# A change to a kernel

A Trainium2 kernel in Tile. Each change is traced through the code before it is run; then its result is given, and at the end why.

## The inputs

From the reference program:

~~~python
D_MODEL = 1024
BATCH = 1
SEQ = 256
DEPTH = 2
GRID_W = 64
CTX_LEN = 256
HEAD_DIM = 64
ATTN_WIDTH = D_MODEL // 2
N_HEADS = ATTN_WIDTH // HEAD_DIM
N_KV_HEADS = N_HEADS // 4
GQA_GROUP = N_HEADS // N_KV_HEADS
KV_WIDTH = N_KV_HEADS * HEAD_DIM
ROPE_PAIRS = HEAD_DIM // 4
ROPE_THETA = 10000.0
Q_BLOCK = 128
ATTN_SCALE = HEAD_DIM ** -0.5
LRU_WIDTH = D_MODEL // 4
LRU_BLOCKS = 4
LRU_BLOCK = LRU_WIDTH // LRU_BLOCKS
LRU_CONV_W = 4
LRU_PAD = (2, 1)
LRU_C = 8.0
SC_WIDTH = D_MODEL // 4
SC_CONV_W = 3
SC_PAD = (1, 1)
MIX_WIDTH = ATTN_WIDTH + LRU_WIDTH + SC_WIDTH
IN_WIDTH = ATTN_WIDTH + 2 * KV_WIDTH + 2 * LRU_WIDTH + 3 * SC_WIDTH
D_FF = (8 * D_MODEL // 3 + 127) // 128 * 128
N_MOD = 9
EPS = 1e-6
kernel_name = 'hymba_style_diffusion_hybrid_block'
_drawn_inputs = setup_inputs
def setup_inputs(seed: int = 0) -> dict:
    key = jax.random.key(seed)
    ks = jax.random.split(key, 24)
    f32 = jnp.float32
    def nrm(k, shape, scale):
        return jax.random.normal(k, shape, f32) * scale
    a_pow = jax.random.uniform(ks[18], (DEPTH, 2, LRU_WIDTH), f32, 0.9, 0.999)
    a_base = a_pow ** (1.0 / LRU_C)
    return {
        'x': nrm(ks[0], (BATCH, SEQ, D_MODEL), 1.0),
        'c': nrm(ks[1], (BATCH, D_MODEL), 1.0),
        'ctx': nrm(ks[2], (BATCH, CTX_LEN, D_MODEL), 1.0),
        'c_ctx': nrm(ks[3], (D_MODEL,), 1.0),
        'w_mod': nrm(ks[4], (DEPTH, D_MODEL, N_MOD * D_MODEL), 0.5 * D_MODEL ** -0.5),
        'b_mod': nrm(ks[5], (DEPTH, N_MOD * D_MODEL), 0.02),
        'norm_g': 1.0 + nrm(ks[6], (DEPTH, 3, D_MODEL), 0.02),
        'w_ffn_in': nrm(ks[7], (DEPTH, 2, D_MODEL, 2 * D_FF), D_MODEL ** -0.5),
        'w_ffn_out': nrm(ks[8], (DEPTH, 2, D_FF, D_MODEL), D_FF ** -0.5),
        'w_in': nrm(ks[9], (DEPTH, D_MODEL, IN_WIDTH), D_MODEL ** -0.5),
        'q_norm_g': 1.0 + nrm(ks[10], (DEPTH, HEAD_DIM), 0.02),
        'k_norm_g': 1.0 + nrm(ks[11], (DEPTH, HEAD_DIM), 0.02),
        'lru_conv_w': nrm(ks[12], (DEPTH, LRU_CONV_W, LRU_WIDTH), LRU_CONV_W ** -0.5),
        'lru_conv_b': nrm(ks[13], (DEPTH, LRU_WIDTH), 0.02),
        'lru_wa': nrm(ks[14], (DEPTH, 2, LRU_BLOCKS, LRU_BLOCK, LRU_BLOCK), LRU_BLOCK ** -0.5),
        'lru_ba': nrm(ks[15], (DEPTH, 2, LRU_WIDTH), 0.02),
        'lru_wx': nrm(ks[16], (DEPTH, 2, LRU_BLOCKS, LRU_BLOCK, LRU_BLOCK), LRU_BLOCK ** -0.5),
        'lru_bx': nrm(ks[17], (DEPTH, 2, LRU_WIDTH), 0.02),
        'lru_lambda': jnp.log(a_base) - jnp.log1p(-a_base),
        'sc_conv_w': nrm(ks[19], (DEPTH, SC_CONV_W, SC_WIDTH), SC_CONV_W ** -0.5),
        'sc_conv_b': nrm(ks[20], (DEPTH, SC_WIDTH), 0.02),
        'grp_norm_g': 1.0 + nrm(ks[21], (DEPTH, MIX_WIDTH), 0.02),
        'w_out': nrm(ks[22], (DEPTH, MIX_WIDTH, D_MODEL), MIX_WIDTH ** -0.5),
        'final_norm_g': 1.0 + nrm(ks[23], (D_MODEL,), 0.02),
    }
def setup_inputs(seed=0):
    import zlib
    import numpy as np
    out = dict(_drawn_inputs(seed))
    spreads = {}
    factors = {'norm_g': 4.97,
     'q_norm_g': 8.0,
     'k_norm_g': 8.0,
     'lru_conv_b': 3.232,
     'lru_ba': 23.888,
     'lru_bx': 8.0,
     'sc_conv_b': 64.0,
     'grp_norm_g': 5.916,
     'final_norm_g': 8.427}
    for name, (base, spread) in spreads.items():
        noise = np.random.default_rng([zlib.crc32(name.encode()), seed]).standard_normal(out[name].shape)
        drawn = base * np.exp(spread * noise) if base else spread * noise
        out[name] = __import__('jax').numpy.asarray(drawn.astype(out[name].dtype))
    for name, factor in factors.items():
        out[name] = (out[name] * factor).astype(out[name].dtype)
    return out
~~~

## The kernel

This version passes the check below. Parts that the changes do not touch are left out, as marked.

~~~python
from contextlib import ExitStack
import numpy as np
import concourse.bass as bass
import concourse.tile as tile
from concourse import mybir
from concourse._compat import with_exitstack
F32 = mybir.dt.float32
F32R = mybir.dt.float32r
BF16 = mybir.dt.bfloat16
AF = mybir.ActivationFunctionType
OP = mybir.AluOpType
AX = mybir.AxisListType
DEPTH, D, KD, SEQ, CTX = 2, 1024, 8, 256, 256
NT = SEQ + CTX
DFF, MF, HALF = 2816, 22, 11
HD, NH, NKV = 64, 8, 2
EPS = 1e-6
NEG = -0.5
CS, XS = (0, CTX), (CTX, NT)
RAWB, NTP, NF = 4, 49, 3
P_BMOD, P_NG, P_GRP, P_FIN = 0, 144, 192, 208
P_LCW, P_LCB, P_SCW, P_SCB = 216, 232, 236, 248
P_BA, P_BX, P_LAM, NPAR = 252, 260, 268, 276
def spread(ws, ms, skip=0):
    out, done = list(ws[:skip]), 0
    ws = ws[skip:]
    for i, w in enumerate(ws):
        out.append(w)
        want = (i + 1) * len(ms) // len(ws)
        out += ms[done:want]
        done = want
    return out
def mods(l, *which):
    return [("m", l, m, t) for m in which for t in range(8)]
def ffn_units(l, f):
    u = []
    for hf in range(2):
        for m in range(hf * HALF, (hf + 1) * HALF):
            u += [("wi", l, f, m, 0), ("wi", l, f, m, 1)]
        u += [("wo", l, f, hf, i) for i in range(HALF)]
    return u
def mix_units(l):
    u = [("mi", l, c) for c in (768, 896, 1024, 1152)]
    u += [("kv", l, i) for i in range(2)] + [("q", l, i) for i in range(4)]
    u += [("mi", l, c) for c in (1536, 1792, 1280, 1664, 1920, 1408)]
    u += [("mo", l, p, m) for p in range(2) for m in range(4)]
    return u
HEAD0 = 8
def plan():
    first = [("m", 0, m, t) for t in range(8) for m in (1, 0)]
    p = spread(ffn_units(0, 0), mods(0, 2, 3, 4, 5, 6, 7), HEAD0 + 2)
    p = first[:2] + p[:HEAD0] + first[2:] + p[HEAD0:]
    p += mix_units(0)
    p += spread(ffn_units(0, 1), mods(0, 8) + mods(1, 0, 1, 2, 3, 4), 6)
    p += spread(ffn_units(1, 0), mods(1, 5, 6, 7, 8), 6)
    p += mix_units(1)
    p += ffn_units(1, 1)
    return p
@with_exitstack
def hybrid_block_kernel(ctx: ExitStack, tc, wpk, xin, pp, cc, qkg, rope, lruw, ident, out):
    nc = tc.nc
    PLAN = plan()
    WPOS = [i for i, u in enumerate(PLAN) if u[0] != "m"]
    const = ctx.enter_context(tc.tile_pool(name="const", bufs=1))
    wp = ctx.enter_context(tc.tile_pool(name="wp", bufs=5))
    tp = ctx.enter_context(tc.tile_pool(name="tp", bufs=NTP))
    psum = ctx.enter_context(tc.tile_pool(name="psum", bufs=8, space=bass.MemoryType.PSUM))
    act, vec = nc.scalar.activation, nc.vector
    stt, tt, ts = vec.scalar_tensor_tensor, vec.tensor_tensor, vec.tensor_scalar
    def f(ap):
        return ap.bitcast(F32)
    def bank():
        t = psum.tile([128, 512], F32, tag="p", name="ps")
        return t
    def T(dt=F32, name="t"):
        t = tp.tile([128, 512], dt, tag="t", name=name)
        return t
    def split(hi, lo, src):
        act(hi, src, AF.Copy)
        tt(lo, src, f(hi), OP.subtract)
    def raw4(name):
        r = wp.tile([128, 1024], F32, tag="raw", name=name, bufs=RAWB + 3)
        return r
    raws = {}
    nxt_dma = [0]
    def dma_to(i):
        while nxt_dma[0] <= min(i, len(PLAN) - 1):
            j = nxt_dma[0]
            r = raw4("raw")
            nc.sync.dma_start(r, wpk[j])
            raws[j] = r
            nxt_dma[0] += 1
    CB = {}
    def load_cb():
        for v in range(2):
            CB[v] = raw4("cb")
            nc.sync.dma_start(CB[v], cc[v].partition_broadcast(128))
            act(CB[v], CB[v], AF.Silu)
    xT = const.tile([128, KD, NT], F32)
    pps = const.tile([128, NPAR], F32)
    load_cb()
    nc.scalar.dma_start(xT[:, 0:4], xin[:, 0:4])
    nc.scalar.dma_start(xT[:, 4:8], xin[:, 4:8])
    nc.scalar.dma_start(pps, pp)
    dma_to(RAWB - 1)
    idf = const.tile([128, 128], F32)
    nc.scalar.dma_start(idf, ident)
    qkb = const.tile([128, DEPTH, 2, HD], F32)
    nc.scalar.dma_start(qkb, qkg.partition_broadcast(128))
    rp = const.tile([128, 2, 2, HD], F32)
    nc.scalar.dma_start(rp, rope)
    idr = const.tile([128, 128], F32R)
    act(idr, idf, AF.Copy)
    eps = const.tile([128, 1], F32)
    vec.memset(eps, EPS)
    tiny = const.tile([128, 1], F32)
    vec.memset(tiny, 1e-30)
    ones = {}
    for n in (1024, 512, 256):
        t = const.tile([128, 128], F32, name=f"ones{n}")
        vec.memset(t, 1.0 / n)
        ones[n] = t
    vp = const.tile([128, 4, NKV, 2, 192], F32R, name="vp")
    modT = const.tile([128, DEPTH, 72, 2], F32)
    ngn = const.tile([128, DEPTH, 3, 8], F32)
    ts(ngn, pps[:, P_NG:P_NG + 48].rearrange("p (l n k) -> p l n k", l=2, n=3), NEG, None, op0=OP.mult)
    grn = const.tile([128, DEPTH, 8], F32)
    ts(grn, pps[:, P_GRP:P_GRP + 16].rearrange("p (l k) -> p l k", l=2), NEG, None, op0=OP.mult)
    fin = const.tile([128, 8], F32)
    ts(fin, pps[:, P_FIN:P_FIN + 8], NEG, None, op0=OP.mult)
    sph = const.tile([128, 8], F32)
    hb = const.tile([128, 16], F32)
    def lru_consts():
        lam = pps[:, P_LAM:P_LAM + 8]
        e_, s_, s2, q_, m_ = (const.tile([128, 8], F32, name=f"spt{i}") for i in range(5))
        act(e_, lam, AF.Abs)
        act(e_, e_, AF.Exp, scale=-1.0)
        ts(s_, e_, 2.0, None, op0=OP.add)
        vec.reciprocal(s_, s_)
        tt(s_, s_, e_, OP.mult)
        tt(s2, s_, s_, OP.mult)
        ts(q_, s2, 1.0 / 17, 1.0 / 15, op0=OP.mult, op1=OP.add)
        for n in (13, 11, 9, 7, 5, 3, 1):
            tt(q_, q_, s2, OP.mult)
            ts(q_, q_, 1.0 / n, None, op0=OP.add)
        tt(q_, q_, s_, OP.mult)
        ts(m_, lam, -1.0, 0.0, op0=OP.mult, op1=OP.max)
        stt(sph, q_, 2.0, m_, op0=OP.mult, op1=OP.add)
        ts(sph, sph, -4.0, None, op0=OP.mult)
        ts(hb, pps[:, P_BA:P_BA + 16], 0.5, None, op0=OP.mult)
    def rope_tables(l):
        r = T(name="rt").rearrange("p (a b c d) -> p a b c d", a=2, b=2, c=2)
        for s in range(2):
            g = qkb[:, l, s, :]
            gv = g.rearrange("p (a h i) -> p a h i", a=2, h=2)
            for j in range(2):
                tt(r[:, 0, s, j, :], rp[:, 0, j, :], g, OP.mult)
                for h in range(2):
                    dst = r[:, 1, s, j, :].rearrange("p (a h i) -> p a h i", a=2, h=2)
                    src = rp[:, 1, j, :].rearrange("p (a h i) -> p a h i", a=2, h=2)
                    tt(dst[:, :, h], src[:, :, h], gv[:, :, 1 - h], OP.mult)
        return r
    def mod_col(l, m, t, v):
        return modT[:, l, m * 8 + t, v:v + 1]
    def mod_unit(l, m, t, raw):
        for v in range(2):
            junk = tp.tile([128, 1024], BF16, tag="t", name="junk")
            stt(junk, raw, 1.0, CB[v], op0=OP.mult, op1=OP.mult, accum_out=mod_col(l, m, t, v))
        if l == 0 and m < 2:
            ks = slice(t, t + 1)
        elif t == 7:
            ks = slice(0, 8)
        else:
            return
        n = ks.stop - ks.start
        mv = modT[:, l, m * 8 + ks.start:m * 8 + ks.stop, :]
        c = P_BMOD + l * 72 + m * 8
        b = pps[:, c + ks.start:c + ks.stop]
        tt(mv, mv, b[:, :, None].to_broadcast([128, n, 2]), OP.add)
        if m in (1, 4, 7):
            g = ngn[:, l, m // 3, ks]
            stt(mv, mv, 1.0, g[:, :, None].to_broadcast([128, n, 2]), op0=OP.add, op1=OP.mult)
        elif m in (2, 8):
            ts(mv, mv, 0.5, None, op0=OP.mult)
    ready = {}
    nxt = [0]
    def advance(i):
        while nxt[0] <= min(i, len(PLAN) - 1):
            j = nxt[0]
            u = PLAN[j]
            r = raws.pop(j)
            if u[0] == "m":
                mod_unit(u[1], u[2], u[3], r)
            elif j < WPOS[HEAD0]:
                parts = [(T(F32R, "w0h"), T(F32R, "w0l")) for _ in range(2)]
                for p, (hi, lo) in enumerate(parts):
                    split(hi, lo, r[:, p * 512:(p + 1) * 512])
                ready[j] = [tuple(x[:, i * 128:(i + 1) * 128] for x in p) for p in parts for i in range(4)]
            else:
                hi = wp.tile([128, 1024], F32R, tag="hi", name="hi")
                lo = wp.tile([128, 1024], F32R, tag="lo", name="lo")
                split(hi, lo, r)
                if u[0] in ("kv", "q"):
                    ready[j] = (hi, lo)
                else:
                    ready[j] = [(hi[:, i * 128:(i + 1) * 128], lo[:, i * 128:(i + 1) * 128]) for i in range(8)]
            nxt[0] += 1
            dma_to(j + RAWB)
    nw = [0]
    def get(key, ahead=2):
        n = nw[0]
        assert PLAN[WPOS[n]] == key, (PLAN[WPOS[n]], key)
        advance(WPOS[min(n + ahead, len(WPOS) - 1)])
        nw[0] += 1
        return ready.pop(WPOS[n])
    def mm3(ps, w, x, first, last):
        (wh, wl), (xh, xl) = w, x
        nc.tensor.matmul(ps, wh, xh, start=first, stop=False)
        nc.tensor.matmul(ps, wh, xl, start=False, stop=False)
        nc.tensor.matmul(ps, wl, xh, start=False, stop=last)
    def vof(cols):
        return [(s, v) for s, v in ((CS, 0), (XS, 1)) if cols[0] <= s[0] and s[1] <= cols[1]]
    class Ssq:
        def __init__(self, n, late=0):
            self.left, self.late = {}, late
            self.n = n
            self.acc = T(name="acc")
            self.loose = {}
        def add(self, src, cols):
            a, b = cols
            i = self.left.get(cols, 0)
            if i == 0:
                for c, v in list(self.left.items()):
                    if c[0] <= a and b <= c[1]:
                        i = v
            self.left[cols] = i + 1
            if i == 0:
                act(self.acc[:, a:b], src, AF.Square)
                return
            sq = T(name="sq")
            act(sq[:, a:b], src, AF.Square)
            if i >= self.n - self.late:
                self.loose.setdefault(cols, []).append(sq)
            else:
                tt(self.acc[:, a:b], self.acc[:, a:b], sq[:, a:b], OP.add)
        def sums(self, cols):
            out = [self.acc]
            for c, v in self.loose.items():
                if c[0] <= cols[0] and cols[1] <= c[1]:
                    out += v
            return out
    def rstd_m2(ssq, n, cols):
        a, b = cols
        st = bank()
        parts = ssq.sums(cols)
        for i, x in enumerate(parts):
            nc.tensor.matmul(st[:, a:b], ones[n], x[:, a:b], start=i == 0, stop=i == len(parts) - 1)
        r0, r1 = T(name="r0"), T(name="r1")
        act(r1[:, a:b], st[:, a:b], AF.Ln, bias=eps)
        act(r0[:, a:b], r1[:, a:b], AF.Exp, scale=-0.5)
        tt(r1[:, a:b], r0[:, a:b], r0[:, a:b], OP.mult)
        stt(r1[:, a:b], st[:, a:b], EPS, r1[:, a:b], op0=OP.add, op1=OP.mult)
        stt(r0[:, a:b], r1[:, a:b], -3.0, r0[:, a:b], op0=OP.add, op1=OP.mult)
        return r0
    FULL, PARTS = (0, NT), [CS, XS]
    LNEXP = "natural_log_exp_and_others"
    ACC = {}
    class Ada:
        def __init__(self, l, n):
            self.l, self.n = l, n
            self.h = [(T(F32R, "hh"), T(F32R, "hl")) for _ in range(KD)]
            self.rs = {}
        def stat(self, cols):
            rs = rstd_m2(ACC[0], D, cols)
            for s, v in vof(cols):
                self.rs[v] = rs
        def make(self, k, cols):
            l, n = self.l, self.n
            hh, hl = self.h[k]
            t = T(name="ht")
            for (a, b), v in vof(cols):
                stt(t[:, a:b], xT[:, k, a:b], mod_col(l, 3 * n + 1, k, v), self.rs[v][:, a:b], op0=OP.mult, op1=OP.mult)
                act(hh[:, a:b], t[:, a:b], AF.Identity, bias=mod_col(l, 3 * n, k, v))
                stt(hl[:, a:b], t[:, a:b], mod_col(l, 3 * n, k, v), f(hh[:, a:b]), op0=OP.add, op1=OP.subtract)
        def at(self, k, cols):
            return [x[:, cols[0]:cols[1]] for x in self.h[k]]
    def residual(l, m, k, ps, cols):
        for (a, b), v in vof(cols):
            stt(xT[:, k, a:b], ps[:, a:b], mod_col(l, m, k, v), xT[:, k, a:b], op0=OP.mult, op1=OP.add)
    def square(k, cols):
        ACC[0].add(xT[:, k, cols[0]:cols[1]], cols)
    def head(h, units, parts, hook=None):
        for cols in parts:
            h.stat(cols)
        ps = [bank() for _ in units]
        for cols in parts:
            a, b = cols
            for k in range(KD):
                if hook:
                    hook(k)
                h.make(k, cols)
                for i, (u, need) in enumerate(units):
                    if cols[0] < need:
                        continue
                    mm3(ps[i][:, a:b], u[k], h.at(k, cols), k == 0, k == KD - 1)
        return ps
    def ffn(l, w, cols, parts, nh, hook=None):
        a, b = cols
        n = 0 if w == 0 else 2
        h = Ada(l, n)
        last_silu = None
        for hf in range(2):
            g = []
            for i in range(HALF):
                m = hf * HALF + i
                if hf == 0 and i < nh:
                    if i == 0:
                        us = [(get(("wi", l, w, j // 2, j % 2), 0 if hook else 2), 0) for j in range(2 * nh)]
                        hps = head(h, us, parts, hook)
                    pg, pu = hps[2 * i], hps[2 * i + 1]
                else:
                    pg, pu = bank(), bank()
                    for s, p in enumerate((pg, pu)):
                        u = get(("wi", l, w, m, s))
                        for k in range(KD):
                            mm3(p[:, a:b], u[k], h.at(k, cols), k == 0, k == KD - 1)
                gf = T(name="gf")
                last_silu = act(gf[:, a:b], pg[:, a:b], AF.Silu).ins
                tt(gf[:, a:b], gf[:, a:b], pu[:, a:b], OP.mult)
                gh, gl = T(F32R, "gh"), T(F32R, "gl")
                split(gh[:, a:b], gl[:, a:b], gf[:, a:b])
                g.append((gh, gl))
            if hf == 1:
                with tc.issue_after(last_silu):
                    nc.scalar.preload_act_table_set(LNEXP)
                ACC[0] = Ssq(8, 2 if cols == FULL else 1)
            tiles = []
            nu = 0
            if hf == 0 or cols != FULL:
                passes = [(range(8), [cols])]
            else:
                passes = [(range(6), [cols]), (range(6, 8), PARTS)]
            for mos, cps in passes:
                for cp in cps:
                    for mo in mos:
                        po = bank()
                        for k in range(HALF):
                            while mo * HALF + k >= len(tiles):
                                tiles += get(("wo", l, w, hf, nu))
                                nu += 1
                            gk = [x[:, cp[0]:cp[1]] for x in g[k]]
                            mm3(po[:, cp[0]:cp[1]], tiles[mo * HALF + k], gk, k == 0, k == HALF - 1)
                        residual(l, 3 * n + 2, mo, po, cp)
                        if hf == 1:
                            square(mo, cp)
    def mixer(l, last):
        oc = XS if last else (0, NT)
        a0 = oc[0]
        ns = 1 if last else 2
        qt0 = 2 if last else 0
        parts = [CS, XS]
        def sv(t):
            return t.rearrange("p (s c) -> p s c", s=2)
        def par(c):
            return pps[:, c:c + 1]
        h = Ada(l, 1)
        lw = raw4("lw")
        nc.sync.dma_start(lw, lruw[l].rearrange("p a b -> p (a b)"))
        us = [(get(("mi", l, c)), 0 if c < 1024 else a0) for c in (768, 896, 1024, 1152)]
        hps = head(h, us, parts)
        ucs, gels = [], []
        for ct in range(2):
            up = tp.tile([128, 2, 260], F32, tag="up", name="up", bufs=2)
# ... lines 374 to 383 left out
        for ct in range(2):
# ... lines 385 to 387 left out
            act(gel, pg, AF.Square)
            ts(gel, gel, 0.044715, 1.0, op0=OP.mult, op1=OP.add)
            tt(gel, gel, pg, OP.mult)
            tanhs.append(act(gel, gel, AF.Tanh, scale=0.7978845608028654).ins)
            stt(gel, gel, 1.0, pg, op0=OP.add, op1=OP.mult)
            gels.append(gel)
        pk = [bank() for _ in range(4)]
        for i in range(2):
            u = [x.rearrange("p (k c) -> p k c", k=4) for x in get(("kv", l, i))]
            for k in range(4):
                for t in range(4):
                    kk = 4 * i + k
                    mm3(pk[t][:, 0:256], h.at(kk, (t * 128, t * 128 + 128)), (u[0][:, k], u[1][:, k]), kk == 0, kk == 7)
        krow = T(name="krow").rearrange("p (t d) -> p t d", t=4)
        for t in range(4):
            act(krow[:, t, :], pk[t][:, 0:128], AF.Copy)
            v = vp[:, t, :, 0, 64:128]
            src = pk[t][:, 128:256].rearrange("p (s d) -> p s d", s=2)
            act(v, src, AF.Copy)
            tt(vp[:, t, :, 1, 64:128], src, f(v), OP.subtract)
        hsum = []
        for ct in range(2):
            hd = []
            uc = ucs[ct]
            for d in range(2):
                th = []
                for z in range(2):
                    ps = bank()
                    c = d * 4 + z * 2 + ct
                    nc.tensor.matmul(ps, lw[:, c * 128:(c + 1) * 128], uc, start=True, stop=True)
# ... lines 418 to 423 left out
                tl = T(name="tl")
                act(tl, th[0], AF.Tanh, scale=spc, bias=spc)
                tanhs.append(act(th[0], th[0], AF.Exp, scale=spc, bias=spc).ins)
                a2 = T(name="a2")
                act(a2, th[0], AF.Square)
                stt(a2, a2, 1.0, tl, op0=OP.add, op1=OP.mult)
                hd.append((th, tl, a2))
            hsum.append(hd)
        with ExitStack() as es:
            for t in tanhs:
                es.enter_context(tc.issue_after(t))
            nc.scalar.preload_act_table_set(LNEXP)
            for ct in range(2):
                for d in range(2):
                    a2 = hsum[ct][d][2]
                    act(a2, a2, AF.Ln, scale=-0.25, bias=tiny)
                    act(a2, a2, AF.Exp, scale=0.5)
        for ct in range(2):
            uc = ucs[ct]
# ... lines 443 to 454 left out
            stt(uc[:, a0:], uc[:, a0:], 0.5, gels[ct], op0=OP.mult, op1=OP.mult)
        pq = {t: bank() for t in range(qt0, 4)}
        for i in range(4):
            u = [x.rearrange("p (k c) -> p k c", k=2) for x in get(("q", l, i))]
            for k in range(2):
                for t in range(qt0, 4):
                    kk = 2 * i + k
                    mm3(pq[t], h.at(kk, (t * 128, t * 128 + 128)), (u[0][:, k], u[1][:, k]), kk == 0, kk == 7)
        def head_rstd(sq, shape, scale):
            r, x, y = (const.tile(shape, F32, tag=f"hr{shape[2]}{i}", name="hr") for i in range(3))
            vec.tensor_reduce(r, sq, axis=AX.X, op=OP.add)
            ts(r, r, 1.0 / HD, EPS, op0=OP.mult, op1=OP.add)
            with ExitStack() as es:
                for t in tanhs:
                    es.enter_context(tc.issue_after(t))
                act(x, r, AF.Ln)
                act(x, x, AF.Exp, scale=-0.5)
            tt(y, x, x, OP.mult)
            tt(y, y, r, OP.mult)
            ts(y, y, -0.5, 1.5, op0=OP.mult, op1=OP.add)
            stt(r, y, scale, x, op0=OP.mult, op1=OP.mult)
            return r
        def rotate(ps, rs, n, s, t):
            w = n * 64
            qn = T(name="qn")[:, 0:w].rearrange("p (h d) -> p h d", d=64)
            tt(qn, ps.rearrange("p (h d) -> p h d", d=64), rs[:, :, None].to_broadcast([128, n, 64]), OP.mult)
            o = T(name="qo")[:, 0:w].rearrange("p (h d) -> p h d", d=64)
            if t < 2:
                tt(o, qn, qkb[:, l, s, :][:, None, :].to_broadcast([128, n, 64]), OP.mult)
                return o
            q2 = T(name="q2")[:, 0:w].rearrange("p (h d) -> p h d", d=64)
            tt(o, qn, rt[:, 0, s, t - 2, :][:, None, :].to_broadcast([128, n, 64]), OP.mult)
            qv = qn.rearrange("p h (a z i) -> p h a z i", a=2, z=2)
            q2v = q2.rearrange("p h (a z i) -> p h a z i", a=2, z=2)
            rv = rt[:, 1, s, t - 2, :].rearrange("p (a z i) -> p a z i", a=2, z=2)
            for z in range(2):
                tt(q2v[:, :, :, z], qv[:, :, :, 1 - z], rv[:, None, :, z].to_broadcast([128, n, 2, 16]), OP.mult)
            tt(o, o, q2, OP.add)
            return o
# ... lines 494 to 496 left out
        sq = T(name="sq").rearrange("p (t d) -> p t d", t=4)
        act(sq, krow, AF.Square)
        ks = head_rstd(sq.rearrange("p t (h d) -> p t h d", d=64), [128, 4, 2], 1.0)
# ... lines 500 to 503 left out
        for kv in range(NKV):
            for z in range(2):
                ps = bank()
                for t in range(4):
                    nc.tensor.transpose(ps[:, t * 128:(t + 1) * 128].bitcast(F32R),
                                        kr[t][:, kv, z].rearrange("p a d -> p (a d)"), idr)
                kt = T(F32R, "kT")
                act(kt, ps, AF.Copy)
                kT.append(kt)
        qr = {}
        for t in range(qt0, 4):
            sq = T(name="sq")
            act(sq, pq[t], AF.Square)
            qs = head_rstd(sq.rearrange("p (o h d) -> p o h d", o=1, d=64), [128, 1, 8], float(HD) ** -0.5)
            o = rotate(pq[t], qs[:, 0], NH, 0, t)
            for hf in range(2):
                rr = T(F32R, "qr").rearrange("p (h z d) -> p h z d", h=4, z=2)
                split(rr[:, :, 0], rr[:, :, 1], o[:, hf * 4:hf * 4 + 4])
                qr[t, hf] = rr
        def proj(c):
            u = get(("mi", l, c))
            ps = bank()
            for k in range(KD):
                mm3(ps[:, a0:], u[k], h.at(k, oc), k == 0, k == KD - 1)
            return ps
        sc, scs = [], {}
        def sc_step(ct, i):
# ... lines 531 to 534 left out
            elif i == 1:
                pss = proj(1792 + 128 * ct)
                pd = tp.tile([128, 2, 260], F32, tag="up", name="pd", bufs=2)
# ... lines 538 to 560 left out
        mg = [(T(F32R, "mh"), T(F32R, "ml")) for _ in range(KD)]
        def softmax(s, hd):
            kv = hd // 4
            P = []
            for g in ([(0, 1)] if s == 0 else [(2,), (3,)]):
                n = len(g)
                w = 512 // n
                nb = const.tile([128, 2], F32, tag="nb", name="nb", bufs=8)[:, 0:n]
                sm = const.tile([128, 2], F32, tag="sm", name="sm", bufs=8)[:, 0:n]
                p, ps = T(name="P"), bank()
                for j, t in enumerate(g):
                    for z in range(2):
                        nc.tensor.matmul(ps[:, j * w:(j + 1) * w], qT[hd][:, t * 128:(t + 1) * 128],
                                         kT[2 * kv + z][:, 0:w], start=z == 0, stop=z == 1)
                vec.tensor_reduce(nb, ps.rearrange("p (j c) -> p j c", j=n), axis=AX.X, op=OP.max, negate=True)
                for j in range(n):
                    act(p[:, j * w:(j + 1) * w], ps[:, j * w:(j + 1) * w], AF.Exp, bias=nb[:, j:j + 1],
                        accum_out=sm[:, j:j + 1])
                vec.reciprocal(sm, sm)
                for j in range(n):
                    pj = p[:, j * w:(j + 1) * w]
                    ts(pj, pj, sm[:, j:j + 1], None, op0=OP.mult)
                    P.append(pj)
            return P
        outs = {0: [], 1: []}
        ssq = {}
        pts = {}
        def values(s, hd, P):
            cols = parts[s]
            nk = 2 if s == 0 else 4
            hp, e, kv = hd // 2, hd % 2, hd // 4
            for k0 in range(0, nk, 2):
# ... lines 593 to 624 left out
        def merge(ts_, n, k0):
            q = Ssq(2, 1)
            for p in ts_:
                q.add(p[:, a0:], oc)
            rs = rstd_m2(q, n, oc)
            for i, p in enumerate(ts_):
                k = k0 + i
                stt(p[:, a0:], p[:, a0:], grn[:, l, k:k + 1], rs[:, a0:], op0=OP.mult, op1=OP.mult)
                split(mg[k][0][:, a0:], mg[k][1][:, a0:], p[:, a0:])
        wos = {}
        def out_part(m):
            if m % 2 == 0:
                wos[0] = get(("mo", l, 0, m // 2))
            ps = bank()
            for k in range(4):
                mm3(ps[:, a0:], wos[0][4 * (m % 2) + k], [x[:, a0:] for x in mg[4 + k]], k == 0, k == 3)
            residual(l, 5, m, ps, oc)
# ... lines 642 to 647 left out
        for i, it in enumerate(items):
            P = nxt_p
            if i + 1 < len(items):
                nxt_p = softmax(*items[i + 1])
            values(*it, P)
            want = (i + 1) * len(fill) // len(items)
            for x in fill[done:want]:
                x()
            done = want
        ACC[0] = Ssq(8, 2)
        u = [get(("mo", l, 1, i)) for i in range(4)]
        for cols in parts[1 if last else 0:]:
            a, b = cols
            for m in range(8):
                ps = bank()
                for k in range(4):
                    mm3(ps[:, a:b], u[m // 2][4 * (m % 2) + k], [x[:, a:b] for x in mg[k]], k == 0, k == 3)
                residual(l, 5, m, ps, cols)
                square(m, cols)
    vp_zero = const.tile([128, 64], F32)
    vec.memset(vp_zero, 0.0)
    for z in (0, 128):
        act(vp[:, :, :, :, z:z + 64].rearrange("p a b c d -> p (a b c) d"),
            vp_zero[:, None, :].to_broadcast([128, 16, 64]), AF.Copy)
    ACC[0] = Ssq(8, 7)
    nc.scalar.preload_act_table_set(LNEXP)
    for k in range(KD):
        square(k, FULL)
    ffn(0, 0, FULL, [FULL], HEAD0 // 2, lambda k: advance(PLAN.index(("m", 0, 0, k))))
    lru_consts()
    mixer(0, False)
    load_cb()
    ffn(0, 1, FULL, PARTS, 2)
    ffn(1, 0, FULL, PARTS, 2)
    mixer(1, True)
    ffn(1, 1, XS, [XS], 2)
    rs = rstd_m2(ACC[0], D, XS)
    for k in range(KD):
        y = T(name="y")
        stt(y[:, 256:], xT[:, k, 256:], fin[:, k:k + 1], rs[:, 256:], op0=OP.mult, op1=OP.mult)
        nc.sync.dma_start(out[:, k, :], y[:, 256:])
def _pack(i):
    f32 = np.float32
    wi, wo, win, wout, wmod = (np.asarray(i[n]) for n in ("w_ffn_in", "w_ffn_out", "w_in", "w_out", "w_mod"))
    P = plan()
    wpk = np.empty((len(P), 128, 1024), f32)
    def kt(a):
        return a.reshape(-1, 128, a.shape[1]).transpose(1, 0, 2)
    for j, u in enumerate(P):
        l = u[1]
        if u[0] == "m":
            c = u[2] * 1024 + u[3] * 128
            wpk[j] = wmod[l][:, c:c + 128].T
        elif u[0] == "wi":
            c = u[4] * DFF + u[3] * 128
            wpk[j].reshape(128, 8, 128)[:] = kt(wi[l, u[2]][:, c:c + 128])
        elif u[0] == "wo":
            for t in range(8):
                mo, k = divmod(u[4] * 8 + t, HALF)
                k += u[3] * HALF
                wpk[j][:, t * 128:(t + 1) * 128] = wo[l, u[2]][k * 128:(k + 1) * 128, mo * 128:(mo + 1) * 128]
# ... lines 709 to 718 left out
    def feat(a):
        a = np.asarray(a)
        return a.reshape(-1, 128).T
    pp = np.concatenate([feat(i[n]) for n in (
        "b_mod", "norm_g", "grp_norm_g", "final_norm_g", "lru_conv_w", "lru_conv_b",
        "sc_conv_w", "sc_conv_b", "lru_ba", "lru_bx", "lru_lambda")], axis=1)
    x = np.concatenate([np.asarray(i["ctx"])[0], np.asarray(i["x"])[0]], axis=0)
    xin = np.ascontiguousarray(x.T.reshape(8, 128, NT).transpose(1, 0, 2))
    cc = np.stack([np.asarray(i["c_ctx"]), np.asarray(i["c"])[0]])
    qkg = np.stack([np.asarray(i["q_norm_g"]), np.asarray(i["k_norm_g"])], axis=1)
    lw = np.zeros((DEPTH, 128, 8, 128), f32)
    wa, wx = np.asarray(i["lru_wa"]), np.asarray(i["lru_wx"])
    for l in range(DEPTH):
        for d in range(2):
            for z, w in enumerate((wa, wx)):
                for ct in range(2):
                    for s in range(2):
# ... lines 736 to 738 left out
    c = np.tile(np.arange(64), rows).astype(f32)
    inv = (f32(10000.0) ** (-np.arange(16, dtype=f32) / f32(16))).astype(f32)
    ang = np.stack([r[:, None] * inv, c[:, None] * inv], axis=1)
    cos, sin = np.cos(ang), np.sin(ang)
    ct_ = np.stack([cos, cos], axis=2).reshape(SEQ, HD)
    st_ = np.stack([-sin, sin], axis=2).reshape(SEQ, HD)
    rope = np.stack([ct_, st_]).reshape(2, 2, 128, HD).transpose(2, 0, 1, 3).astype(f32)
    return dict(wpk=wpk, xin=xin, pp=pp, cc=cc, qkg=qkg, rope=rope, lruw=lw, ident=np.eye(128, dtype=f32))
def kernel(**inputs):
    import concourse.bacc as _bacc
    import concourse.tile as _tile
    from concourse.bass_utils import run_bass_kernel_spmd as _run
    nc = _bacc.Bacc("TRN2", target_bir_lowering=False, num_devices=1)
    arrays, args = {}, []
    for name, a in _pack(inputs).items():
        a = np.ascontiguousarray(a)
        arrays[f"in_{name}_dram"] = a
        args.append(nc.dram_tensor(f"in_{name}_dram", a.shape, mybir.dt.from_np(a.dtype), kind="ExternalInput").ap())
    args.append(nc.dram_tensor("out_0_dram", (128, KD, SEQ), F32, kind="ExternalOutput").ap())
    with _tile.TileContext(nc) as tc:
        hybrid_block_kernel(tc, *args)
    r = _run(nc, [arrays], core_ids=[0])
    y = np.asarray(r.results[0]["out_0_dram"])
    return np.ascontiguousarray(y.transpose(2, 1, 0).reshape(1, SEQ, D))
~~~

## The check

Each version is built for the chip and then run in the instruction-level simulator with its race detector on. The run must end, and the outputs must be finite and agree with the reference within bounds. A version can fail by a data race, a semaphore race, a deadlock, NaN or inf, wrong values, a read of memory that it has not written, or a refusal by the build. The simulator fills memory that was never written with NaN and refuses most reads of bytes that still belong to an earlier tile. Tile gives a tile its slot at its first write; tiles of one tag take their slots in the order in which the code first writes them, while other ready work may be reordered; a deadlock over slots is found when the kernel is built.

## Change 1, to the kernel above

~~~diff
--- before.py
+++ after.py
@@ -17,7 +17,7 @@
 EPS = 1e-6
 NEG = -0.5
 CS, XS = (0, CTX), (CTX, NT)
-RAWB, NTP, NF = 4, 49, 3
+RAWB, NTP, NF, HSTAT, ACTN = 4, 48, 5, 4, 1
 P_BMOD, P_NG, P_GRP, P_FIN = 0, 144, 192, 208
 P_LCW, P_LCB, P_SCW, P_SCB = 216, 232, 236, 248
 P_BA, P_BX, P_LAM, NPAR = 252, 260, 268, 276
@@ -45,11 +45,12 @@
     u += [("mi", l, c) for c in (1536, 1792, 1280, 1664, 1920, 1408)]
     u += [("mo", l, p, m) for p in range(2) for m in range(4)]
     return u
-HEAD0 = 8
+HEAD0 = 6
+KORD = (4, 5, 6, 7, 0, 1, 2, 3)
 def plan():
-    first = [("m", 0, m, t) for t in range(8) for m in (1, 0)]
     p = spread(ffn_units(0, 0), mods(0, 2, 3, 4, 5, 6, 7), HEAD0 + 2)
-    p = first[:2] + p[:HEAD0] + first[2:] + p[HEAD0:]
+    first = [("m", 0, m, t) for t in range(4) for m in (1, 0)]
+    p = [("p", 0, m, i) for m in (1, 0) for i in range(4)] + p[:HEAD0] + first + p[HEAD0:]
     p += mix_units(0)
     p += spread(ffn_units(0, 1), mods(0, 8) + mods(1, 0, 1, 2, 3, 4), 6)
     p += spread(ffn_units(1, 0), mods(1, 5, 6, 7, 8), 6)
@@ -57,10 +58,10 @@
     p += ffn_units(1, 1)
     return p
 @with_exitstack
-def hybrid_block_kernel(ctx: ExitStack, tc, wpk, xin, pp, cc, qkg, rope, lruw, ident, out):
+def hybrid_block_kernel(ctx: ExitStack, tc, wpk, xin, pp, cc, cct, qkg, rope, lruw, ident, out):
     nc = tc.nc
     PLAN = plan()
-    WPOS = [i for i, u in enumerate(PLAN) if u[0] != "m"]
+    WPOS = [i for i, u in enumerate(PLAN) if u[0] not in "mp"]
     const = ctx.enter_context(tc.tile_pool(name="const", bufs=1))
     wp = ctx.enter_context(tc.tile_pool(name="wp", bufs=5))
     tp = ctx.enter_context(tc.tile_pool(name="tp", bufs=NTP))
@@ -90,21 +91,37 @@
             nc.sync.dma_start(r, wpk[j])
             raws[j] = r
             nxt_dma[0] += 1
+    LNEXP = "natural_log_exp_and_others"
     CB = {}
     def load_cb():
         for v in range(2):
             CB[v] = raw4("cb")
             nc.sync.dma_start(CB[v], cc[v].partition_broadcast(128))
             act(CB[v], CB[v], AF.Silu)
+    def first_cb():
+        for v in range(2):
+            for j in range(2):
+                ps = bank()
+                nc.tensor.matmul(ps, ones[1024][0:1, :], crow[2 * v + j][0:1, :], start=True, stop=True)
+                act(CB[v][:, j * 512:(j + 1) * 512], ps, AF.Copy, scale=1024.0)
     xT = const.tile([128, KD, NT], F32)
     pps = const.tile([128, NPAR], F32)
-    load_cb()
-    nc.scalar.dma_start(xT[:, 0:4], xin[:, 0:4])
-    nc.scalar.dma_start(xT[:, 4:8], xin[:, 4:8])
+    idf = const.tile([128, 128], F32)
+    ccT = const.tile([128, KD, 2], F32)
+    nc.scalar.dma_start(ccT, cct)
+    crow = [T(name="crow") for _ in range(4)]
+    for j in range(4):
+        nc.scalar.dma_start(crow[j][0:1, :], cc[j // 2, j % 2 * 512:j % 2 * 512 + 512].unsqueeze(0))
     nc.scalar.dma_start(pps, pp)
-    dma_to(RAWB - 1)
-    idf = const.tile([128, 128], F32)
     nc.scalar.dma_start(idf, ident)
+    act(ccT, ccT, AF.Silu)
+    for r in crow:
+        act(r[0:1, :], r[0:1, :], AF.Silu)
+    CB.update({v: raw4("cb") for v in range(2)})
+    dma_to(3)
+    nc.sync.dma_start(xT[:, 4:8], xin[:, 4:8])
+    nc.sync.dma_start(xT[:, 0:4], xin[:, 0:4])
+    nc.scalar.preload_act_table_set(LNEXP)
     qkb = const.tile([128, DEPTH, 2, HD], F32)
     nc.scalar.dma_start(qkb, qkg.partition_broadcast(128))
     rp = const.tile([128, 2, 2, HD], F32)
@@ -167,16 +184,29 @@
             junk = tp.tile([128, 1024], BF16, tag="t", name="junk")
             stt(junk, raw, 1.0, CB[v], op0=OP.mult, op1=OP.mult, accum_out=mod_col(l, m, t, v))
         if l == 0 and m < 2:
-            ks = slice(t, t + 1)
+            mod_finish(l, m, slice(t, t + 1))
         elif t == 7:
-            ks = slice(0, 8)
-        else:
-            return
+            mod_finish(l, m, slice(0, 8))
+    mp = {}
+    def mod_products(m, i, raw):
+        if i == 0:
+            mp[m] = bank()
+        for j in range(2):
+            nc.tensor.matmul(mp[m][0:2, :], ccT[:, 2 * i + j, :], raw[:, j * 512:(j + 1) * 512],
+                             start=i + j == 0, stop=i + j == 4)
+        if i == 3:
+            row = T(name="modrow")
+            act(row[0:2, :], mp[m][0:2, :], AF.Copy)
+            pt = bank()
+            for t in range(4):
+                nc.tensor.transpose(pt[:, 2 * t:2 * t + 2], row[0:2, t * 128:(t + 1) * 128], idf[0:2, 0:2])
+            mod_finish(0, m, slice(4, 8), pt[:, 0:8].rearrange("p (t v) -> p t v", v=2))
+    def mod_finish(l, m, ks, src=None):
         n = ks.stop - ks.start
         mv = modT[:, l, m * 8 + ks.start:m * 8 + ks.stop, :]
         c = P_BMOD + l * 72 + m * 8
         b = pps[:, c + ks.start:c + ks.stop]
-        tt(mv, mv, b[:, :, None].to_broadcast([128, n, 2]), OP.add)
+        tt(mv, mv if src is None else src, b[:, :, None].to_broadcast([128, n, 2]), OP.add)
         if m in (1, 4, 7):
             g = ngn[:, l, m // 3, ks]
             stt(mv, mv, 1.0, g[:, :, None].to_broadcast([128, n, 2]), op0=OP.add, op1=OP.mult)
@@ -191,7 +221,9 @@
             r = raws.pop(j)
             if u[0] == "m":
                 mod_unit(u[1], u[2], u[3], r)
-            elif j < WPOS[HEAD0]:
+            elif u[0] == "p":
+                mod_products(u[2], u[3], r)
+            elif WPOS[4] <= j < WPOS[HEAD0]:
                 parts = [(T(F32R, "w0h"), T(F32R, "w0l")) for _ in range(2)]
                 for p, (hi, lo) in enumerate(parts):
                     split(hi, lo, r[:, p * 512:(p + 1) * 512])
@@ -263,8 +295,8 @@
         stt(r0[:, a:b], r1[:, a:b], -3.0, r0[:, a:b], op0=OP.add, op1=OP.mult)
         return r0
     FULL, PARTS = (0, NT), [CS, XS]
-    LNEXP = "natural_log_exp_and_others"
     ACC = {}
+    DEFER = {}
     class Ada:
         def __init__(self, l, n):
             self.l, self.n = l, n
@@ -290,19 +322,31 @@
     def square(k, cols):
         ACC[0].add(xT[:, k, cols[0]:cols[1]], cols)
     def head(h, units, parts, hook=None):
-        for cols in parts:
-            h.stat(cols)
+        order = KORD if hook else range(KD)
+        late = DEFER.pop(0, [])
+        for x in late[:1]:
+            x()
+        if hook:
+            h.rs = {0: first_stat, 1: first_stat}
+        else:
+            h.stat(parts[0])
+        for x in late[1:]:
+            x()
         ps = [bank() for _ in units]
-        for cols in parts:
+        for j, cols in enumerate(parts):
             a, b = cols
-            for k in range(KD):
+            for i, k in enumerate(order):
+                if i == HSTAT and j + 1 < len(parts):
+                    h.stat(parts[j + 1])
                 if hook:
                     hook(k)
                 h.make(k, cols)
-                for i, (u, need) in enumerate(units):
+                for q, (p, (u, need)) in enumerate(zip(ps, units)):
                     if cols[0] < need:
                         continue
-                    mm3(ps[i][:, a:b], u[k], h.at(k, cols), k == 0, k == KD - 1)
+                    if hook and i == 0:
+                        units[q] = u, need = get(u, int(q + 1 < len(units))), need
+                    mm3(p[:, a:b], u[k], h.at(k, cols), i == 0, i == KD - 1)
         return ps
     def ffn(l, w, cols, parts, nh, hook=None):
         a, b = cols
@@ -315,7 +359,8 @@
                 m = hf * HALF + i
                 if hf == 0 and i < nh:
                     if i == 0:
-                        us = [(get(("wi", l, w, j // 2, j % 2), 0 if hook else 2), 0) for j in range(2 * nh)]
+                        us = [("wi", l, w, j // 2, j % 2) for j in range(2 * nh)]
+                        us = [(u if hook else get(u), 0) for u in us]
                         hps = head(h, us, parts, hook)
                     pg, pu = hps[2 * i], hps[2 * i + 1]
                 else:
@@ -336,23 +381,27 @@
                 ACC[0] = Ssq(8, 2 if cols == FULL else 1)
             tiles = []
             nu = 0
+            def out_tile(mo, cp):
+                nonlocal nu
+                po = bank()
+                for k in range(HALF):
+                    while mo * HALF + k >= len(tiles):
+                        tiles.extend(get(("wo", l, w, hf, nu)))
+                        nu += 1
+                    gk = [x[:, cp[0]:cp[1]] for x in g[k]]
+                    mm3(po[:, cp[0]:cp[1]], tiles[mo * HALF + k], gk, k == 0, k == HALF - 1)
+                residual(l, 3 * n + 2, mo, po, cp)
+                if hf == 1:
+                    square(mo, cp)
             if hf == 0 or cols != FULL:
-                passes = [(range(8), [cols])]
+                for mo in range(8):
+                    out_tile(mo, cols)
             else:
-                passes = [(range(6), [cols]), (range(6, 8), PARTS)]
-            for mos, cps in passes:
-                for cp in cps:
-                    for mo in mos:
-                        po = bank()
-                        for k in range(HALF):
-                            while mo * HALF + k >= len(tiles):
-                                tiles += get(("wo", l, w, hf, nu))
-                                nu += 1
-                            gk = [x[:, cp[0]:cp[1]] for x in g[k]]
-                            mm3(po[:, cp[0]:cp[1]], tiles[mo * HALF + k], gk, k == 0, k == HALF - 1)
-                        residual(l, 3 * n + 2, mo, po, cp)
-                        if hf == 1:
-                            square(mo, cp)
+                for mo in range(6):
+                    out_tile(mo, cols)
+                for mo in (6, 7):
+                    out_tile(mo, CS)
+                DEFER[0] = [lambda mo=mo: out_tile(mo, XS) for mo in (6, 7)]
     def mixer(l, last):
         oc = XS if last else (0, NT)
         a0 = oc[0]
@@ -392,19 +441,13 @@
             stt(gel, gel, 1.0, pg, op0=OP.add, op1=OP.mult)
             gels.append(gel)
         pk = [bank() for _ in range(4)]
-        for i in range(2):
+        def kv_part(i):
             u = [x.rearrange("p (k c) -> p k c", k=4) for x in get(("kv", l, i))]
             for k in range(4):
                 for t in range(4):
                     kk = 4 * i + k
                     mm3(pk[t][:, 0:256], h.at(kk, (t * 128, t * 128 + 128)), (u[0][:, k], u[1][:, k]), kk == 0, kk == 7)
-        krow = T(name="krow").rearrange("p (t d) -> p t d", t=4)
-        for t in range(4):
-            act(krow[:, t, :], pk[t][:, 0:128], AF.Copy)
-            v = vp[:, t, :, 0, 64:128]
-            src = pk[t][:, 128:256].rearrange("p (s d) -> p s d", s=2)
-            act(v, src, AF.Copy)
-            tt(vp[:, t, :, 1, 64:128], src, f(v), OP.subtract)
+        kv_part(0)
         hsum = []
         for ct in range(2):
             hd = []
@@ -429,6 +472,14 @@
                 stt(a2, a2, 1.0, tl, op0=OP.add, op1=OP.mult)
                 hd.append((th, tl, a2))
             hsum.append(hd)
+        kv_part(1)
+        krow = T(name="krow").rearrange("p (t d) -> p t d", t=4)
+        for t in range(4):
+            act(krow[:, t, :], pk[t][:, 0:128], AF.Copy)
+            v = vp[:, t, :, 0, 64:128]
+            src = pk[t][:, 128:256].rearrange("p (s d) -> p s d", s=2)
+            act(v, src, AF.Copy)
+            tt(vp[:, t, :, 1, 64:128], src, f(v), OP.subtract)
         with ExitStack() as es:
             for t in tanhs:
                 es.enter_context(tc.issue_after(t))
@@ -460,8 +511,8 @@
                 for t in range(qt0, 4):
                     kk = 2 * i + k
                     mm3(pq[t], h.at(kk, (t * 128, t * 128 + 128)), (u[0][:, k], u[1][:, k]), kk == 0, kk == 7)
-        def head_rstd(sq, shape, scale):
-            r, x, y = (const.tile(shape, F32, tag=f"hr{shape[2]}{i}", name="hr") for i in range(3))
+        def head_rstd(sq, shape, scale, t=0):
+            r, x, y = (const.tile(shape, F32, tag=f"hr{shape[2]}{i}{t}", name="hr") for i in range(3))
             vec.tensor_reduce(r, sq, axis=AX.X, op=OP.add)
             ts(r, r, 1.0 / HD, EPS, op0=OP.mult, op1=OP.add)
             with ExitStack() as es:
@@ -476,8 +527,10 @@
             return r
         def rotate(ps, rs, n, s, t):
             w = n * 64
-            qn = T(name="qn")[:, 0:w].rearrange("p (h d) -> p h d", d=64)
-            tt(qn, ps.rearrange("p (h d) -> p h d", d=64), rs[:, :, None].to_broadcast([128, n, 64]), OP.mult)
+            qn = ps.rearrange("p (h d) -> p h d", d=64)
+            if rs is not None:
+                qn = T(name="qn")[:, 0:w].rearrange("p (h d) -> p h d", d=64)
+                tt(qn, ps.rearrange("p (h d) -> p h d", d=64), rs[:, :, None].to_broadcast([128, n, 64]), OP.mult)
             o = T(name="qo")[:, 0:w].rearrange("p (h d) -> p h d", d=64)
             if t < 2:
                 tt(o, qn, qkb[:, l, s, :][:, None, :].to_broadcast([128, n, 64]), OP.mult)
@@ -510,16 +563,16 @@
                 kt = T(F32R, "kT")
                 act(kt, ps, AF.Copy)
                 kT.append(kt)
-        qr = {}
+        qr, qs = {}, {}
         for t in range(qt0, 4):
             sq = T(name="sq")
             act(sq, pq[t], AF.Square)
-            qs = head_rstd(sq.rearrange("p (o h d) -> p o h d", o=1, d=64), [128, 1, 8], float(HD) ** -0.5)
-            o = rotate(pq[t], qs[:, 0], NH, 0, t)
+            o = rotate(pq[t], None, NH, 0, t)
             for hf in range(2):
                 rr = T(F32R, "qr").rearrange("p (h z d) -> p h z d", h=4, z=2)
                 split(rr[:, :, 0], rr[:, :, 1], o[:, hf * 4:hf * 4 + 4])
                 qr[t, hf] = rr
+            qs[t] = head_rstd(sq.rearrange("p (o h d) -> p o h d", o=1, d=64), [128, 1, 8], float(HD) ** -0.5, t)
         def proj(c):
             u = get(("mi", l, c))
             ps = bank()
@@ -573,13 +626,18 @@
                         nc.tensor.matmul(ps[:, j * w:(j + 1) * w], qT[hd][:, t * 128:(t + 1) * 128],
                                          kT[2 * kv + z][:, 0:w], start=z == 0, stop=z == 1)
                 vec.tensor_reduce(nb, ps.rearrange("p (j c) -> p j c", j=n), axis=AX.X, op=OP.max, negate=True)
-                for j in range(n):
-                    act(p[:, j * w:(j + 1) * w], ps[:, j * w:(j + 1) * w], AF.Exp, bias=nb[:, j:j + 1],
+                for j, t in enumerate(g):
+                    r = qs[t][:, 0, hd:hd + 1]
+                    tt(nb[:, j:j + 1], nb[:, j:j + 1], r, OP.mult)
+                    act(p[:, j * w:(j + 1) * w], ps[:, j * w:(j + 1) * w], AF.Exp, scale=r, bias=nb[:, j:j + 1],
                         accum_out=sm[:, j:j + 1])
                 vec.reciprocal(sm, sm)
                 for j in range(n):
                     pj = p[:, j * w:(j + 1) * w]
-                    ts(pj, pj, sm[:, j:j + 1], None, op0=OP.mult)
+                    if last and ACTN:
+                        act(pj, pj, AF.Copy, scale=sm[:, j:j + 1])
+                    else:
+                        ts(pj, pj, sm[:, j:j + 1], None, op0=OP.mult)
                     P.append(pj)
             return P
         outs = {0: [], 1: []}
@@ -656,24 +714,37 @@
             done = want
         ACC[0] = Ssq(8, 2)
         u = [get(("mo", l, 1, i)) for i in range(4)]
-        for cols in parts[1 if last else 0:]:
+        def out_attn(m, cols):
             a, b = cols
+            ps = bank()
+            for k in range(4):
+                mm3(ps[:, a:b], u[m // 2][4 * (m % 2) + k], [x[:, a:b] for x in mg[k]], k == 0, k == 3)
+            residual(l, 5, m, ps, cols)
+            square(m, cols)
+        if last:
             for m in range(8):
-                ps = bank()
-                for k in range(4):
-                    mm3(ps[:, a:b], u[m // 2][4 * (m % 2) + k], [x[:, a:b] for x in mg[k]], k == 0, k == 3)
-                residual(l, 5, m, ps, cols)
-                square(m, cols)
+                out_attn(m, XS)
+        else:
+            for m in range(8):
+                out_attn(m, CS)
+            DEFER[0] = [lambda: [out_attn(m, XS) for m in range(3)], lambda: [out_attn(m, XS) for m in range(3, 8)]]
     vp_zero = const.tile([128, 64], F32)
     vec.memset(vp_zero, 0.0)
     for z in (0, 128):
         act(vp[:, :, :, :, z:z + 64].rearrange("p a b c d -> p (a b c) d"),
             vp_zero[:, None, :].to_broadcast([128, 16, 64]), AF.Copy)
-    ACC[0] = Ssq(8, 7)
-    nc.scalar.preload_act_table_set(LNEXP)
-    for k in range(KD):
+    ACC[0] = Ssq(8, 2)
+    for k in KORD:
         square(k, FULL)
-    ffn(0, 0, FULL, [FULL], HEAD0 // 2, lambda k: advance(PLAN.index(("m", 0, 0, k))))
+    advance(3)
+    first_stat = rstd_m2(ACC[0], D, FULL)
+    advance(7)
+    def first_hook(k):
+        if k == KORD[1]:
+            first_cb()
+        if k < 4:
+            advance(PLAN.index(("m", 0, 0, k)))
+    ffn(0, 0, FULL, [FULL], HEAD0 // 2, first_hook)
     lru_consts()
     mixer(0, False)
     load_cb()
@@ -695,7 +766,9 @@
         return a.reshape(-1, 128, a.shape[1]).transpose(1, 0, 2)
     for j, u in enumerate(P):
         l = u[1]
-        if u[0] == "m":
+        if u[0] == "p":
+            wpk[j].reshape(128, 2, 512)[:] = kt(wmod[0][u[3] * 256:(u[3] + 1) * 256, u[2] * 1024 + 512:u[2] * 1024 + 1024])
+        elif u[0] == "m":
             c = u[2] * 1024 + u[3] * 128
             wpk[j] = wmod[l][:, c:c + 128].T
         elif u[0] == "wi":
@@ -725,6 +798,7 @@
     x = np.concatenate([np.asarray(i["ctx"])[0], np.asarray(i["x"])[0]], axis=0)
     xin = np.ascontiguousarray(x.T.reshape(8, 128, NT).transpose(1, 0, 2))
     cc = np.stack([np.asarray(i["c_ctx"]), np.asarray(i["c"])[0]])
+    cct = cc.reshape(2, 8, 128).transpose(2, 1, 0)
     qkg = np.stack([np.asarray(i["q_norm_g"]), np.asarray(i["k_norm_g"])], axis=1)
     lw = np.zeros((DEPTH, 128, 8, 128), f32)
     wa, wx = np.asarray(i["lru_wa"]), np.asarray(i["lru_wx"])
@@ -743,7 +817,7 @@
     ct_ = np.stack([cos, cos], axis=2).reshape(SEQ, HD)
     st_ = np.stack([-sin, sin], axis=2).reshape(SEQ, HD)
     rope = np.stack([ct_, st_]).reshape(2, 2, 128, HD).transpose(2, 0, 1, 3).astype(f32)
-    return dict(wpk=wpk, xin=xin, pp=pp, cc=cc, qkg=qkg, rope=rope, lruw=lw, ident=np.eye(128, dtype=f32))
+    return dict(wpk=wpk, xin=xin, pp=pp, cc=cc, cct=cct, qkg=qkg, rope=rope, lruw=lw, ident=np.eye(128, dtype=f32))
 def kernel(**inputs):
     import concourse.bacc as _bacc
     import concourse.tile as _tile
~~~

### Trace

**1. Hunks, in order.**
- `NTP` 49→48 (tag `t`); `HSTAT`, `ACTN` added.
- `HEAD0` 8→6, `KORD`; plan gains eight `"p"` units; `WPOS` skips `"m"` and `"p"`.
- Start: `ccT`, four `crow` tiles, `first_cb` through PSUM, `xT` loads on sync, table preload earlier.
- `mod_unit` splits off `mod_finish`; new `mod_products` (banks `mp`, `pt`).
- `advance`: only units 4 and 5 use tag `t`.
- `head`: `DEFER`, `KORD`, mid-loop `stat`, late `get`.
- `ffn`: `out_tile`, with the XS half of tiles 6 and 7 deferred.
- Mixer: kv projection in two parts; `head_rstd` tags per `t`; unscaled q; the scale moves into softmax; ACT normalisation when `last`; `out_attn` deferred for XS.
- Pack: `"p"` layout, `cct`.

**2. Plan and keys.** Indices 0..7 are p units, 8..13 the six head weights, 14..21 are (1,t),(0,t) for t=0..3. Does `u[0] not in "mp"` drop "mi" or "mo"? It is a substring test, and neither is a substring of "mp". `WPOS[0]`=8 and `WPOS[5]`=13. Head keys `(j // 2, j % 2)` for j=0..5 follow `ffn_units`, and the loop resumes at i=3, so the assert in `get` holds.

**3. mod_products.** Packed unit i holds rows 256i..256i+255 as [128,2,512], columns m·1024+512 onward. The matmul takes `ccT[:, 2 * i + j, :]` [128,2] and raw [128,512], giving [2,512], one bank. Start is only at (0,0). Stop is `i + j == 4`, met only by (3,1). `cct` is [128,8,2] with element (p,k,v)=cc[v,128k+p], which matches. Four transposes put t=4..7 in columns 0..7 of `pt`. Nothing there accumulates, so each transpose clearing bits is harmless. `mod_finish` covers ks 4:8 with bias `pps[c+4:c+8]`; its one PSUM operand is `src`. `modT` columns 4..7 are written by this add before any read, and columns 0..3 by the m units.

**4. First CB.** Who writes `CB` before `mod_unit`? The first m unit is index 14. At i=0 the gets advance at most to 13; `first_cb` runs at k=5, and k=0 comes at the fifth position. Each product is crow·(1/1024), copied with scale 1024, exact powers of two. Only row 0 of `crow` is written and only row 0 is read. Raw slots: the DMAs emitted before `first_cb` reach index 17, so unread units 14..17 hold four, and CB takes two of the remaining three once older raws are split. None of those splits needs CB, so no cycle.

**5. PSUM at the start.** `mp[1]`, `pt`, `st`, `mp[0]`, `pt` are all consumed without the head. Six head banks leave two; the four `first_cb` banks rotate through these, each freed by its ACT copy.

**6. Chained assignment.** `units[q] = u, need = get(...), need`: the right side is evaluated first with the old key, then `units[q]` gets the pair, then `u` is unpacked. Later k find weights. Start and stop use `i`, the position, while weights and h use `k`; the inner index is `q`, so `i` is not overwritten. Units 0..3 take four of five `hi` slots and units 4,5 take eight `t` tiles. The last `get` has ahead 0.

**7. Deferred ffn tiles.** Do the closures call `get` out of order? The CS calls for mo=6,7 reach index 87, so all 11 units are loaded. The XS calls load none. Units 8,9,10 stay held and mi0, mi1 fill the five slots. mi2's split waits for unit 8, released by deferred matmuls that need only `g` and a bank. Those are emitted after the waiting splits, but they need no new `hi` tile, and ready work may be reordered. `hf`, `g`, `n`, `tiles` keep their last values after return.

**8. Deferred out_attn.** `u` holds four `hi` slots, wi0 the fifth. wi1..wi5 wait, released in turn by m=0..7 XS and then by the head. Raw: wi1..wi5 plus two CB tiles make exactly seven. CB's DMAs follow wi5 in code, so slots exist without any further release. No junk tile comes before the closures, because the spread skips six units.

**9. Sums.** ffn case: six FULL adds; CS mo=6 finds the container with i=6 and goes loose, mo=7 gets i=7; XS repeats this from FULL's 6. Mixer case: CS and XS count independently 0..7. `stat(CS)` follows one closure, and its loose lists are complete. `stat(XS)` comes at i=4 of the CS pass, after `late[1:]`. `ACC[0]` is not replaced before that. Every XS residual precedes `make` on XS.

**10. Banks in head.** XS matmuls start in the same bank only after that unit's CS group has stopped, so cleared bits cost nothing. The mid-loop `st` is another bank, with four units in use.

**11. kv split.** `pk` keeps four banks over the LRU part, and LRU products rotate through the others once `hps` is read. uc and gelu do not need `pk`. kv1's `hi` tile does not depend on LRU. `krow` moves behind the LRU tiles of tag `t`: 16 h, 2 uc, 2 gel and 16 LRU make 36, below 48. The omitted conv lines are not judged.

**12. Softmax scaling.** Rotation and gain are linear, so a row scale commutes. `nb` = −max, times r = rstd/8 > 0, then exp(r·s − r·max), the same value with its maximum at 0. Logits of a few hundred cost about 1e-5 in fp32 rounding. `qs[t]` exists for t in 2,3 when last; the s=0 group needs 0,1, present when not last. Are the r tiles overwritten between t? Tags `hr8{i}{t}` differ. Mixer 1 reuses them after mixer 0's readers. In `rotate`, each multiply has at most one PSUM operand.

**13. ACT normalisation.** `act(pj, pj, AF.Copy, scale=sm[...])` has a [128,1] pointer scale, which the Trainium skill's ScalarE page allows for ACTIVATE; Copy's special operand handling is not detailed there. Copy is in every table set.

**14. Tag t at 48.** ffn peak: 16 h + 22 g = 38, plus gf, acc and squares. Head after ffn: g is released by closures emitted before h's first writes. The attention peak lies partly in omitted lines (`values`, `sc_step`); the visible change there drops `qn`. This remains the open risk for a slot deadlock. SBUF otherwise shrinks by 2 KiB against under 1 KiB of growth.

**15. Forecast.** No fault was found. The riskiest new access is the deferred XS work reading held weights and updating `xT` and the sums; it is closed by `for x in late[1:]` standing before any XS `stat` or `make`. The remaining doubts are the smaller tile count and the Copy scale. A pass is expected.

Verdict before the run: it passes the check (chance of passing: 82 in 100).

### Result

The version passed the check.

## Why change 1 passed

A near version deadlocked:

~~~text
DeadlockException: Deadlock detected!
Tile pd_3973 (needed by I-3974, InstMemset from kernel.py::591) is waiting for a slot of tag 'up' of pool 'tp' (bufs=2); all of that tag's slots are held by up_3357, up_3366.
Tile ps_332 (needed by I-333, InstMatmult from kernel.py::105) is waiting for a slot of tag 'p' of pool 'psum' (bufs=8); all of that tag's slots are held by ps_229, ps_230, ps_231, ps_232, ps_233, ps_234, ps_235, ps_236.
If the tiles on a line above must be live at the same time, raise bufs= for their tag or give some of them another tag.
  line 832, in kernel: with _tile.TileContext(nc) as tc:
~~~

From that version to this one:

~~~diff
--- before.py
+++ after.py
@@ -46,5 +46,5 @@
     u += [("mo", l, p, m) for p in range(2) for m in range(4)]
     return u
-HEAD0 = 8
+HEAD0 = 6
 KORD = (4, 5, 6, 7, 0, 1, 2, 3)
 def plan():
~~~

The place most easily broken is the PSUM budget while the first head is open. `head` gives every unit a bank, and that bank is read only after the last of the eight k positions. At position 1, `if k == KORD[1]: first_cb()` asks for more banks. `HEAD0 = 6` leaves two of `bufs=8`; each `first_cb` matmul is drained by its own `act(CB[v]...)`, so four products rotate through two banks.

In the near version, `HEAD0 = 8` makes `HEAD0 // 2` = 4 pairs, so eight banks. The message lists exactly eight holders, ps_229 to ps_236, and the waiter ps_332 is a matmul. Counting from the hunk header, its printed source line is the matmul in `first_cb`. The cycle is closed by data: the head cannot finish k = 0..3 without `modT` columns that `mod_unit` computes from `CB`, and `CB` needs the ninth bank. The pd_3973 line, with tag `up` held by up_3357 and up_3366, is likely downstream of that stall.

The kernel before the change also had `HEAD0 = 8`, but filled `CB` by DMA and took no further bank once the head's own banks were open. The rule, bufs slots per tag, comes from the code and the message; here each bank is held until its readers finish. Tile found the cycle while building, so the near version gives no program.

The trace in hindsight. The forecast was right. Step 5 decided it: "Six head banks leave two; the four `first_cb` banks rotate through these, each freed by its ACT copy." That is the margin the near version lacks, though step 15 ranked the deferred XS work as the riskier access. Recounted: the stop flag falls only at (3,1); DMAs reach index 17 before `first_cb`; eight `w0` tiles; last tile index 87; seven raw slots at `load_cb`. The pass settles, for this build and simulator, the doubts over 48 slots of tag `t` and over `AF.Copy` with a pointer scale; chip behaviour was not run. Steps 11 and 14 rested partly on left-out lines.

To carry over. When a change puts PSUM work inside a loop whose accumulation banks stay open, count the open banks plus the new ones against `bufs`, and check whether the loop needs the new work's result before it can release any bank.
